# Starting credit of one on loop-carried semaphores in the RWKV pair loop and the expert loop

A Trainium2 kernel in raw Bass, reviewed for correctness before it was run.

## The reference

~~~python
import jax, jax.numpy as jnp
from jax import lax
import numpy as np
D_MODEL = 1024
BATCH = 1
SEQ = 512
DEPTH = 1
GRID_W = 64
CTX_LEN = 256
D_MIX = D_MODEL
EPS = 1e-6
ML_W = D_MIX // 2
ML_HEADS = 4
ML_DH = ML_W // ML_HEADS
ML_CHUNK = 64
CONV_W = 3
ML_COLS = 4 * ML_W + 4 * ML_HEADS
RW_W = D_MIX - ML_W
RW_DH = 64
RW_HEADS = RW_W // RW_DH
RW_LORA_W = 64
RW_LORA_A = 64
RW_LORA_G = 160
RW_LN_EPS = 64e-5
RW_COLS = 3 * RW_W + 2 * RW_LORA_W + 2 * RW_LORA_A + RW_LORA_G
RW_SPLITS = (RW_W, 2 * RW_W, 3 * RW_W, 3 * RW_W + 2 * RW_LORA_W, 3 * RW_W + 2 * RW_LORA_W + 2 * RW_LORA_A)
P_IN = ML_COLS + RW_COLS
N_EXPERTS = 16
EC_FACTOR = 2
D_EXPERT = 2816
kernel_name = "hybrid_mlstm_rwkv7_ecmoe_dit"
F32 = jnp.float32
def rmsnorm(x, g):
    xf = x.astype(F32)
    y = xf * lax.rsqrt(jnp.mean(xf * xf, axis=-1, keepdims=True) + EPS)
    return (y * g).astype(x.dtype)
def centred_dwconv(z, w, b):
    K = w.shape[0]
    p = K // 2
    T = z.shape[1]
    zp = jnp.pad(z, ((0, 0), (p, p), (0, 0)))
    out = zp[:, 0:T] * w[0]
    for i in range(1, K):
        out = out + zp[:, i:i + T] * w[i]
    return out + b
def token_shift(z, mu_prev, mu_next):
    prev = jnp.pad(z, ((0, 0), (1, 0), (0, 0)))[:, :-1]
    nxt = jnp.pad(z, ((0, 0), (0, 1), (0, 0)))[:, 1:]
    return z + mu_prev * (prev - z) + mu_next * (nxt - z)
def to_col_major(z, rows):
    B, T, C = z.shape
    return z.reshape(B, rows, GRID_W, C).transpose(0, 2, 1, 3).reshape(B, T, C)
def from_col_major(z, rows):
    B, T, C = z.shape
    return z.reshape(B, GRID_W, rows, C).transpose(0, 2, 1, 3).reshape(B, T, C)
def _chunks(a, nc):
    B, H, T = a.shape[:3]
    return jnp.moveaxis(a.reshape(B, H, nc, T // nc, *a.shape[3:]), 2, 0)
def mlstm_chunkwise(q, k, v, log_i, log_f, state):
    T = q.shape[2]
    L = ML_CHUNK
    nc = T // L
    causal = jnp.tril(jnp.ones((L, L), bool))
    def step(carry, inp):
        C, n, m = carry
        qb, kb, vb, li, lf = inp
        b = jnp.cumsum(lf, axis=-1)
        Dm = jnp.where(causal, b[..., :, None] - b[..., None, :] + li[..., None, :], -jnp.inf)
        inter = b + m[..., None]
        m_t = jnp.maximum(inter, jnp.max(Dm, axis=-1))
        Wts = jnp.exp(Dm - m_t[..., None]) * jnp.einsum('bhld,bhsd->bhls', qb, kb)
        w_inter = jnp.exp(inter - m_t)
        num = Wts @ vb + w_inter[..., None] * jnp.einsum('bhvk,bhlk->bhlv', C, qb)
        den = jnp.sum(Wts, axis=-1) + w_inter * jnp.einsum('bhk,bhlk->bhl', n, qb)
        h = num / jnp.maximum(jnp.abs(den), jnp.exp(-m_t))[..., None]
        bL = b[..., -1]
        dec = bL[..., None] - b + li
        m_new = jnp.maximum(bL + m, jnp.max(dec, axis=-1))
        wk = jnp.exp(dec - m_new[..., None])
        s_old = jnp.exp(bL + m - m_new)
        C_new = s_old[..., None, None] * C + jnp.einsum('bhl,bhlv,bhlk->bhvk', wk, vb, kb)
        n_new = s_old[..., None] * n + jnp.einsum('bhl,bhlk->bhk', wk, kb)
        return (C_new, n_new, m_new), h
    xs = (_chunks(q, nc), _chunks(k, nc), _chunks(v, nc), _chunks(log_i, nc), _chunks(log_f, nc))
    state, hs = lax.scan(step, state, xs)
    B, H, _, d = q.shape
    return jnp.moveaxis(hs, 0, 2).reshape(B, H, T, d), state
def mlstm_group(u, conv_w, conv_b, gate_b, norm_g, states):
    B, T, _ = u.shape
    u = u.astype(F32)
    zqk, zv, zo, zg = jnp.split(u, (2 * ML_W, 3 * ML_W, 4 * ML_W), axis=-1)
    qk = jax.nn.silu(centred_dwconv(zqk, conv_w, conv_b))
    heads = lambda a: a.reshape(B, T, ML_HEADS, ML_DH).transpose(0, 2, 1, 3)
    q = heads(qk[..., :ML_W])
    k = heads(qk[..., ML_W:]) * (ML_DH ** -0.5)
    v = heads(zv)
    g = (zg + gate_b).reshape(B, T, 4, ML_HEADS).transpose(2, 0, 3, 1)
    li_f, lf_f = g[0], jax.nn.log_sigmoid(g[1])
    li_b, lf_b = g[2], jax.nn.log_sigmoid(g[3])
    flip = lambda a: jnp.flip(a, axis=2)
    h_f, st_f = mlstm_chunkwise(q, k, v, li_f, lf_f, states[0])
    h_b, st_b = mlstm_chunkwise(flip(q), flip(k), flip(v), flip(li_b), flip(lf_b), states[1])
    h = h_f + flip(h_b)
    h = h * lax.rsqrt(jnp.mean(h * h, axis=-1, keepdims=True) + EPS) * norm_g.reshape(ML_HEADS, 1, ML_DH)
    h = h.transpose(0, 2, 1, 3).reshape(B, T, ML_W) * jax.nn.sigmoid(zo)
    return h, (st_f, st_b)
def rwkv7_scan(r, w, k, v, kk, a, S0, reverse):
    def step(S, inp):
        r_t, w_t, k_t, v_t, kk_t, a_t = inp
        sa = jnp.einsum('bhvk,bhk->bhv', S, -kk_t)
        S = S * w_t[:, :, None, :] + sa[..., None] * (kk_t * a_t)[:, :, None, :] + v_t[..., None] * k_t[:, :, None, :]
        return S, jnp.einsum('bhvk,bhk->bhv', S, r_t)
    xs = tuple(jnp.moveaxis(t, 1, 0) for t in (r, w, k, v, kk, a))
    S, ys = lax.scan(step, S0, xs, reverse=reverse)
    return jnp.moveaxis(ys, 0, 1), S
def rwkv_group(u, mu, w0, w_up, a0, a_up, g_up, k_k, k_a, r_k, ln_g, ln_b, states):
    B, T, _ = u.shape
    u = token_shift(u.astype(F32), mu[0], mu[1])
    r, k, v, wd, ad, gd = jnp.split(u, RW_SPLITS, axis=-1)
    wd = wd.reshape(B, T, 2, RW_LORA_W)
    ad = ad.reshape(B, T, 2, RW_LORA_A)
    log_w = -jax.nn.softplus(-(w0 + jnp.einsum('btjr,jrc->btjc', jnp.tanh(wd), w_up))) - 0.5
    decay = jnp.exp(-jnp.exp(log_w))
    a = jax.nn.sigmoid(a0 + jnp.einsum('btjr,jrc->btjc', ad, a_up))
    g = jax.nn.sigmoid(gd) @ g_up
    hd = lambda t: t.reshape(*t.shape[:-1], RW_HEADS, RW_DH)
    kk = hd(k * k_k)
    kk = kk / jnp.maximum(jnp.sqrt(jnp.sum(kk * kk, axis=-1, keepdims=True)), 1e-12)
    k_dir = hd(k[:, :, None] * (1 + (a - 1) * k_a))
    a, decay, r, v = hd(a), hd(decay), hd(r), hd(v)
    y_f, s_f = rwkv7_scan(r, decay[:, :, 0], k_dir[:, :, 0], v, kk, a[:, :, 0], states[0], False)
    y_b, s_b = rwkv7_scan(r, decay[:, :, 1], k_dir[:, :, 1], v, kk, a[:, :, 1], states[1], True)
    y = y_f + y_b
    mean = jnp.mean(y, axis=-1, keepdims=True)
    var = jnp.mean((y - mean) ** 2, axis=-1, keepdims=True)
    y = (y - mean) * lax.rsqrt(var + RW_LN_EPS) * hd(ln_g) + hd(ln_b)
    bonus = jnp.sum(jnp.sum(r[:, :, None] * k_dir * r_k, axis=-1, keepdims=True), axis=2) * v
    return (y + bonus).reshape(B, T, RW_W) * g, (s_f, s_b)
def expert_choice_ffn(h, router_w, w1, w3, w2):
    B, T, D = h.shape
    cap = EC_FACTOR * T // N_EXPERTS
    aff = jax.nn.softmax((h @ router_w).astype(F32), axis=-1)
    gate, idx = lax.top_k(jnp.swapaxes(aff, 1, 2), cap)
    xs = jax.vmap(lambda hb, ib: hb[ib])(h, idx)
    hid = jax.nn.silu(jnp.einsum('becd,edf->becf', xs, w1)) * jnp.einsum('becd,edf->becf', xs, w3)
    ys = jnp.einsum('becf,efd->becd', hid, w2) * gate[..., None].astype(h.dtype)
    return jax.vmap(lambda yb, ib: jnp.zeros((T, D), yb.dtype).at[ib.reshape(-1)].add(yb.reshape(-1, D)))(ys, idx)
def mlstm_zero_state(B):
    z = (jnp.zeros((B, ML_HEADS, ML_DH, ML_DH), F32), jnp.zeros((B, ML_HEADS, ML_DH), F32), jnp.zeros((B, ML_HEADS), F32))
    return (z, z)
def rwkv_zero_state(B):
    S = jnp.zeros((B, RW_HEADS, RW_DH, RW_DH), F32)
    return (S, S)
def setup_inputs(seed: int = 0) -> dict:
    key = jax.random.key(seed)
    ks = iter(jax.random.split(key, 40))
    nrm = lambda shape, s: jax.random.normal(next(ks), shape, F32) * s
    L = DEPTH
    f_bias = jnp.linspace(3.0, 6.0, ML_HEADS, dtype=F32)
    zb = jnp.zeros((ML_HEADS,), F32)
    gate_base = jnp.concatenate([zb, f_bias, zb, f_bias])
    return {
        "x": nrm((BATCH, SEQ, D_MODEL), 1.0),
        "c": nrm((BATCH, D_MODEL), 1.0),
        "ctx": nrm((BATCH, CTX_LEN, D_MODEL), 1.0),
        "c_ctx": nrm((D_MODEL,), 1.0),
        "mod_w": nrm((L, D_MODEL, 6 * D_MODEL), 0.5 * D_MODEL ** -0.5),
        "mod_b": nrm((L, 6 * D_MODEL), 0.02),
        "norm1_g": 1.0 + nrm((L, D_MODEL), 0.05),
        "w_in": nrm((L, D_MODEL, P_IN), D_MODEL ** -0.5),
        "ml_conv_w": nrm((L, CONV_W, 2 * ML_W), CONV_W ** -0.5),
        "ml_conv_b": nrm((L, 2 * ML_W), 0.02),
        "ml_gate_b": gate_base + nrm((L, 4 * ML_HEADS), 0.1),
        "ml_norm_g": 1.0 + nrm((L, ML_W), 0.05),
        "rw_mu": jax.random.uniform(next(ks), (L, 2, RW_COLS), F32, 0.05, 0.45),
        "rw_w0": jnp.linspace(-6.0, 1.0, RW_W, dtype=F32) + nrm((L, 2, RW_W), 0.1),
        "rw_w_up": nrm((L, 2, RW_LORA_W, RW_W), 0.1 * RW_LORA_W ** -0.5),
        "rw_a0": nrm((L, 2, RW_W), 0.1),
        "rw_a_up": nrm((L, 2, RW_LORA_A, RW_W), 0.1 * RW_LORA_A ** -0.5),
        "rw_g_up": nrm((L, RW_LORA_G, RW_W), RW_LORA_G ** -0.5),
        "rw_k_k": 0.85 + nrm((L, RW_W), 0.05),
        "rw_k_a": 1.0 + nrm((L, RW_W), 0.05),
        "rw_r_k": nrm((L, RW_HEADS, RW_DH), 0.1),
        "rw_ln_g": 1.0 + nrm((L, RW_W), 0.05),
        "rw_ln_b": nrm((L, RW_W), 0.02),
        "w_out": nrm((L, D_MIX, D_MODEL), D_MIX ** -0.5),
        "norm2_g": 1.0 + nrm((L, D_MODEL), 0.05),
        "router_w": nrm((L, D_MODEL, N_EXPERTS), D_MODEL ** -0.5),
        "exp_w1": nrm((L, N_EXPERTS, D_MODEL, D_EXPERT), D_MODEL ** -0.5),
        "exp_w3": nrm((L, N_EXPERTS, D_MODEL, D_EXPERT), D_MODEL ** -0.5),
        "exp_w2": nrm((L, N_EXPERTS, D_EXPERT, D_MODEL), D_EXPERT ** -0.5),
        "final_g": 1.0 + nrm((D_MODEL,), 0.05),
    }
def reference(x, c, ctx, c_ctx, mod_w, mod_b, norm1_g, w_in, ml_conv_w, ml_conv_b, ml_gate_b, ml_norm_g,
              rw_mu, rw_w0, rw_w_up, rw_a0, rw_a_up, rw_g_up, rw_k_k, rw_k_a, rw_r_k, rw_ln_g, rw_ln_b,
              w_out, norm2_g, router_w, exp_w1, exp_w3, exp_w2, final_g):
    B, n, _ = x.shape
    rows = n // GRID_W
    h, hc = x, ctx
    for l in range(DEPTH):
        last = l == DEPTH - 1
        m_lat = (jax.nn.silu(c) @ mod_w[l] + mod_b[l])[:, None, :]
        m_ctx = (jax.nn.silu(c_ctx) @ mod_w[l] + mod_b[l])[None, None, :]
        sh1, sc1, g1, sh2, sc2, g2 = jnp.split(m_lat, 6, axis=-1)
        csh1, csc1, cg1, csh2, csc2, cg2 = jnp.split(m_ctx, 6, axis=-1)
        u_c = (rmsnorm(hc, norm1_g[l]) * (1 + csc1) + csh1) @ w_in[l]
        u_l = (rmsnorm(h, norm1_g[l]) * (1 + sc1) + sh1) @ w_in[l]
        ml_args = (ml_conv_w[l], ml_conv_b[l], ml_gate_b[l], ml_norm_g[l])
        rw_args = (rw_mu[l], rw_w0[l], rw_w_up[l], rw_a0[l], rw_a_up[l], rw_g_up[l], rw_k_k[l], rw_k_a[l],
                   rw_r_k[l], rw_ln_g[l], rw_ln_b[l])
        ml_c, ml_st = mlstm_group(u_c[..., :ML_COLS], *ml_args, mlstm_zero_state(B))
        rw_c, rw_st = rwkv_group(u_c[..., ML_COLS:], *rw_args, rwkv_zero_state(B))
        ml_l, _ = mlstm_group(u_l[..., :ML_COLS], *ml_args, ml_st)
        rw_l, _ = rwkv_group(to_col_major(u_l[..., ML_COLS:], rows), *rw_args, rw_st)
        rw_l = from_col_major(rw_l, rows)
        mix_l = jnp.concatenate([ml_l, rw_l], axis=-1).astype(h.dtype) @ w_out[l]
        h = h + g1 * mix_l
        h = h + g2 * expert_choice_ffn(rmsnorm(h, norm2_g[l]) * (1 + sc2) + sh2, router_w[l], exp_w1[l], exp_w3[l], exp_w2[l])
        if not last:
            mix_c = jnp.concatenate([ml_c, rw_c], axis=-1).astype(hc.dtype) @ w_out[l]
            hc = hc + cg1 * mix_c
            hc = hc + cg2 * expert_choice_ffn(rmsnorm(hc, norm2_g[l]) * (1 + csc2) + csh2, router_w[l], exp_w1[l], exp_w3[l], exp_w2[l])
    return rmsnorm(h, final_g)
_drawn_inputs = setup_inputs
def setup_inputs(seed=0):
    import zlib
    import numpy as np
    out = dict(_drawn_inputs(seed))
    spreads = {}
    factors = {'mod_b': 3.11,
     'norm1_g': 4.067,
     'ml_conv_b': 64.0,
     'ml_norm_g': 7.904,
     'rw_w_up': 8.0,
     'rw_a0': 8.0,
     'rw_a_up': 8.0,
     'rw_k_k': 14.944,
     'rw_k_a': 4.091,
     'rw_ln_g': 7.755,
     'rw_ln_b': 64.0,
     'norm2_g': 5.322}
    for name, (base, spread) in spreads.items():
        noise = np.random.default_rng([zlib.crc32(name.encode()), seed]).standard_normal(out[name].shape)
        drawn = base * np.exp(spread * noise) if base else spread * noise
        out[name] = __import__('jax').numpy.asarray(drawn.astype(out[name].dtype))
    for name, factor in factors.items():
        out[name] = (out[name] * factor).astype(out[name].dtype)
    return out
~~~

## The kernel before

This version passed the check below.

Parts that the change does not touch are left out, as marked.

~~~python
from contextlib import ExitStack
import concourse.bass as bass
from concourse import mybir
F32 = mybir.dt.float32
ALU = mybir.AluOpType
ACT = mybir.ActivationFunctionType
X = mybir.AxisListType.X
P = 128
D = 1024
KD = D // P
TL, TC = 512, 256
TT = TL + TC
NL, NC = TL // P, TC // P
GW = 64
GR = TL // GW
EPS = 1e-6
MLW, MLH = 512, 4
MLD = MLW // MLH
RWW, RWH, RWD = 512, 8, 64
PAIRS = RWH // 2
L = 64
CC, CL = TC // L, TL // L
CH = CC + CL
LN_EPS = 64e-5
E_HALF = 0.6065306597126334
NE, CAP, DE = 16, 64, 2816
FE = DE // P
NEG = -1.0
VECS = {}
# ... lines 30 to 42 left out
class Space:
# ... lines 44 to 46 left out
    def sb(self, name, shape, dt=F32):
        return self.ctx.enter_context(self.nc.sbuf_tensor(name, shape, dt))
    def ps(self, name, shape, dt=F32):
        return self.ctx.enter_context(self.nc.psum_tensor(name, shape, dt))
    def sem(self, name):
        h = self.nc.alloc_semaphore(name)
# ... lines 53 to 67 left out
def front(nc, t, keep, ms, Q):
    with ExitStack() as ctx:
        m = Space(nc, ctx)
        SLOTS = 3
# ... lines 72 to 95 left out
        vec_zero, ident_ok, vec_T, cols_ok = m.sem("vec_zero"), m.sem("ident_ok"), m.sem("vec_T"), m.sem("cols_ok")
        silu_ok, s1_ok, bsrc_ok, bT = m.sem("silu_ok"), m.sem("s1_ok"), m.sem("bsrc_ok"), m.sem("bT")
        sq_ok, root_ok, xs_ok = m.sem("sq_ok"), m.sem("root_ok"), m.sem("xs_ok")
        rstd_ok = m.sem("rstd_ok")
# ... lines 100 to 184 left out
        def _(pe):
# ... lines 186 to 190 left out
            last.then_inc(vec_T, 1)
            pe.wait_ge(silu_ok, 1)
            for n in range(12):
                pe.wait_ge(ring_in[n % SLOTS], 16 * (n // SLOTS + 1))
# ... lines 195 to 234 left out
        def _(a):
            a.wait_ge(cols_ok, 1)
            a.activation(csil[:, 0, :], cv("c", 0, 8), ACT.Silu)
            a.activation(csil[:, 1, :], cv("c_ctx", 0, 8), ACT.Silu).then_inc(silu_ok, 1)
            for i in range(NL + NC):
                a.wait_ge(x_in, 16 * (NL + NC))
# ... lines 241 to 296 left out
        def _(v):
# ... lines 298 to 326 left out
            for i, (kind, j, n, c0, w) in enumerate(tasks):
                b0, b1 = two_banks(i)
                if kind in "qk":
# ... lines 330 to 333 left out
                    for s0, src, n_ in segs:
                        A = acc[:, nst % 3, s0:s0 + n_]
# ... lines 336 to 338 left out
                elif kind == "rw":
# ... lines 340 to 344 left out
                    for s0, n_, d0 in segs:
                        A, Z = dst[:, d0:d0 + n_], z[:, s0:s0 + n_]
# ... lines 347 to 351 left out
def mlstm(nc, t, keep):
    with ExitStack() as ctx:
        m = Space(nc, ctx)
        rows = keep["gate_rows"]
        R = 36
# ... lines 357 to 359 left out
        B = m.sb("cum_log_f", [R, TT])
        A = m.sb("log_weight", [R, TT])
        M = m.sb("running_max", [R, TT])
# ... lines 363 to 368 left out
        W = m.sb("weights", [P, 2, 2, NC + NL, TL])
# ... lines 370 to 394 left out
        NK = NC + NL
# ... lines 396 to 414 left out
        def _(pe):
# ... lines 416 to 426 left out
            def scores(h):
                for kt in range(NK):
# ... lines 429 to 431 left out
                    pe.matmul(st[:, n % 2, :], keep["mk"][:, h, kt * P:(kt + 1) * P] if kt < NC else
                              keep["mk"][:, h, TC + (kt - NC) * P:TC + (kt - NC + 1) * P],
                              keep["mq"][:, h, :], start=True, stop=True).then_inc(st_mm, 1)
            def values(h):
                pe.wait_ge(w_ok, 2 * NK * (h + 1))
                if h >= 1:
# ... lines 438 to 451 left out
            for h in range(MLH):
                if h + 1 < MLH:
                    neg_max(h + 1)
                    scores(h + 1)
                values(h)
            for h in range(MLH):
                pe.wait_ge(norm_ok, 1)
# ... lines 459 to 484 left out
        def _(v):
# ... lines 486 to 496 left out
            F_, BW = slice(0, 4), slice(32, 36)
# ... lines 498 to 507 left out
            link(nc.vector.tensor_copy(acol[:].rearrange("p a b -> p (a b)"), hp[:, 0, 0:NK * R]))
            v.sem_inc(acols_ok, 1)
            def exponents(h):
                for kt in range(NK):
# ... lines 512 to 570 left out
def rwkv(nc, t, keep):
    with ExitStack() as ctx:
        m = Space(nc, ctx)
        rw, rg, col = keep["rw"], keep["rg"], keep["col"]
        LV = 6
# ... lines 576 to 592 left out
        BK = [m.sb(f"bk{d}", [P, CH, 2, L]) for d in range(2)]
        KR = [m.sb(f"kr{d}", [P, CH, 2, L]) for d in range(2)]
        GB = [[m.sb(f"gram{d}{h}", [P, CH, 3, L]) for h in range(2)] for d in range(2)]
        SV = [[m.sb(f"sav{d}{h}", [P, CH, L]) for h in range(2)] for d in range(2)]
        RU = [m.sb(f"ru{d}", [P, CH, 2, L]) for d in range(2)]
# ... lines 598 to 600 left out
        PT, S, DG = Xi, C0, C1
# ... lines 602 to 606 left out
        NB = 6
# ... lines 608 to 617 left out
        NG = len(groups)
        NLOAD = 4
# ... lines 620 to 654 left out
        def _(g):
            link = Chain(g, sem("pool_chain"))
            ps_ = nc.gpsimd
            def sel(o, pat, base, cm, op=ALU.is_ge):
                link(ps_.affine_select(out=o, in_=o, compare_op=op, fill=0.0, base=base, pattern=pat, channel_multiplier=cm))
            link(ps_.memset(gm[:], 1.0))
            link(ps_.memset(lm[:], 0.0))
            link(ps_.memset(reset[:], 1.0))
            link(ps_.memset(reset[:].rearrange("p (c l) -> p c l", l=L)[:, :, 0:1], 0.0))
            link(ps_.memset(bones[:], 0.0))
            link(ps_.memset(lneps[:], LN_EPS))
            for h in range(2):
                link(ps_.memset(bones[half(h), half(h)], 1.0))
                hs_ = half(h)
                sel(gm[hs_, 0, 0:L], [[1, L]], -1, -1)
                sel(gm[hs_, 0, L:P], [[1, L]], 0, -1)
                sel(gm[hs_, 1, 0:L], [[-1, L]], -1, 1)
                sel(gm[hs_, 1, L:P], [[-1, L]], 0, 1)
                for l in range(LV):
                    b = 1 << l
                    n = L // (2 * b)
                    for d in range(2):
                        v_ = lm[hs_, d, l, :].rearrange("p (j s b) -> p j s b", j=n, s=2)[:, :, 1 - d, :]
                        link(ps_.memset(v_, 1.0))
                        sel(v_, [[-2 * b, n], [0, b]], -b * d, 1)
                        sel(v_, [[2 * b, n], [0, b]], b - 1 + b * d, -1)
                link(ps_.tensor_copy(i2[hs_, :], ident[hs_, hs_]))
            g.wait_ge(lw_in, 16 * NLOAD)
            ps_.memset(sc[:], 0.0).then_inc(cst, 1)
            g.wait_ge(pcs, 1)
            with g.Fori(0, PAIRS) as it:
                g.wait_ge(sem("pass_done"), it)
                ps_.tensor_copy(sc[:].rearrange("p (a n) -> p a n", a=1), pc[:, bass.ds(it, 1), :])
                one = lambda a: a.rearrange("p (a n) -> p a n", a=1)
                ps_.tensor_copy(wus[:], wup[:, bass.ds(it * P, P)])
                ps_.tensor_copy(aus[:], aup[:, bass.ds(it * P, P)])
                ps_.tensor_copy(gus[:, 0, :], gup[:, 0, bass.ds(it * P, P)])
                ps_.tensor_copy(gus[0:32, 1, :], gup[0:32, 1, bass.ds(it * P, P)])
                ps_.tensor_copy(one(vs[:]), rw[:, bass.ds(it + 8, 1), :]).then_inc(sem("pair_in"), 1)
                for l in range(LV):
                    for gi, (d, q) in enumerate(groups):
                        C = (C0, C1)[l % 2][d]
                        if l == 0:
                            for h in range(2):
                                g.wait_ge(sem("v_G"), it * per["G"] + 6 * d + 3 * h + q + 1)
                            if gi == 0:
                                g.wait_ge(sem("prep_used"), 2 * it + 2)
                        elif l >= 2:
                            g.wait_ge(sem("mm_P"), it * per["P"] + NG * (l - 2) + gi + 1)
                        else:
                            pass
                        for h in range(2):
                            last = ps_.tensor_tensor(C[half(h), cs(q), :], GB[d][h][half(h), cs(q), 0, :],
                                                     lm[half(h), d, l, :].unsqueeze(1).to_broadcast([L, 4, L]), ALU.mult)
                        last.then_inc(sem("C"), 1)
                for d in range(2):
                    g.wait_ge(sem("mm_P"), (it + 1) * per["P"])
                    ps_.tensor_tensor(DG[d][:], i2[:].unsqueeze(1).to_broadcast([P, CH, L]),
                                      ecl[:, d, :].unsqueeze(2).to_broadcast([P, CH, L]), ALU.mult).then_inc(sem("DG"), 1)
        @block.tensor
        def _(pe):
            pe.wait_ge(cst, 1)
            pe.wait_ge(tanh_ok, 1)
            with pe.Fori(0, PAIRS) as it:
                def W(name, n, cnt):
                    pe.wait_ge(sem(name), it * n + cnt)
                    pe.sem_inc(sem("passed"), 1)
                def done(last, name):
                    last.then_inc(sem(name), 1)
                def claim(stage, i):
                    n = place[(stage, i)]
                    if n >= NB:
                        st_, j = seq[n - NB]
                        for e in takers[st_]:
                            W(f"{e}_{st_}", per[st_], j + 1)
                W("pair_in", 1, 1)
                W("pass_done", 1, 0)
                W("kk_sq", 1, 1)
                pe.matmul(ps[:, 4, :], bones[:], T2[0][:, 0:512], start=True, stop=True)
                done(pe.matmul(ps[:, 5, 0:TC], bones[:], T2[0][:, 512:TT], start=True, stop=True), "mm_ss")
                for d in range(2):
                    if d == 1:
                        W("lora_out", 2, 1)
                    for j, wsl in enumerate((wus, aus)):
                        for b_, (c0, c1) in enumerate(((0, 512), (512, TT))):
                            last = pe.matmul(ps[:, 2 * j + b_, 0:c1 - c0], wsl[half(d), :], rw[half(d), 12 + j, c0:c1], start=True, stop=True)
                    done(last, "mm_lora")
                pe.matmul(ps[:, 7, :], gus[:, 0, :], rg[:, 0, :], start=True, stop=False)
                done(pe.matmul(ps[:, 7, :], gus[0:32, 1, :], rg[0:32, 1, :], start=False, stop=True), "mm_gate")
                W("lora_out", 2, 2)
                W("ss_out", 1, 1)
                for i in range(3):
                    claim("VT", i)
                    for c in range(4):
                        last = pe.transpose(at("VT", i)[0:L, c * P:(c + 1) * P], vs[:, (4 * i + c) * L:(4 * i + c + 1) * L], ident[:])
                    done(last, "mm_VT")
                for d in range(2):
                    W("prep", 2, d + 1)
                    for i in range(6):
                        h, q = i // 3, i % 3
                        claim("G", 6 * d + i)
                        w = 1 if q == 0 else 2
                        for c in range(4):
                            cc = 4 * q + c
                            last = pe.matmul(at("G", 6 * d + i)[:, c * P:c * P + w * L], BK[d][half(h), cc, :, :],
                                             KR[d][half(h), cc, 0:w, :], start=True, stop=True)
                        done(last, "mm_G")
# ... lines 762 to 791 left out
                for l in range(1, LV):
                    C = (C0, C1)[l % 2]
# ... lines 794 to 858 left out
        def _(a):
# ... lines 860 to 863 left out
            with a.Fori(0, PAIRS) as it:
                def W(name, n, cnt):
                    a.wait_ge(sem(name), it * n + cnt)
                def done(last, name):
                    last.then_inc(sem(name), 1)
# ... lines 869 to 929 left out
                    a.copy(SV[d][0][0:64, cs(q), :], src[0:64, :, L:P])
                    done(a.copy(SV[d][1][64:P, cs(q), :], src[64:P, :, L:P]), "a_M3")
                for i, (d, q) in enumerate(groups):
                    W("mm_M5", NG, i + 1)
                    done(a.copy(RU[d][:, cs(q), 1, :], at("M5", i)[:, 0:4 * L].rearrange("p (c l) -> p c l", l=L)), "a_M5")
                W("mm_Y", 1, 1)
                done(a.copy(ytile, ps[:, 6, :]), "y_out")
                W("ycent", 1, 1)
                done(a.activation(ysqt, yctr, ACT.Square), "ysq")
                W("mm_var", 1, 1)
                done(a.activation(yrt, ps[:, 1, :], ACT.Sqrt, scale=1.0 / RWD, bias=lneps[:, 0:1]), "yroot")
        @block.vector
        def _(v):
            vv = nc.vector
            v.wait_ge(cst, 1)
            def c_(name, j0, n=PAIRS):
                tile, at_, _ = VECS[name]
                return col[:, tile, at_ + j0:at_ + j0 + n]
            pch = Chain(v, sem("pack_chain"))
            for j in range(2):
                vv.tensor_copy(pc[:, :, j], c_("rw_w0", 4 * j))
                vv.tensor_copy(pc[:, :, 2 + j], c_("rw_a0", 4 * j))
            vv.tensor_copy(pc[:, :, 4], c_("rw_k_k", 0))
            vv.tensor_copy(pc[:, :, 5], c_("rw_k_a", 0))
            vv.tensor_scalar(pc[:, :, 6], c_("rw_k_a", 0), -1.0, 1.0, ALU.mult, ALU.add)
            vv.tensor_copy(pc[:, :, 7], c_("rw_r_k", 0))
            vv.tensor_copy(pc[:, :, 8], c_("rw_ln_g", 0))
            vv.memset(pc[:, :, 10:12], 0.0)
            pch(vv.tensor_copy(pc[:, :, 9], c_("rw_ln_b", 0)))
            v.sem_inc(pcs, 1)
            with v.Fori(0, PAIRS) as it:
                link = Chain(v, sem("dve_chain"), it * RW_LINKS)
                def W(name, n, cnt):
                    v.wait_ge(sem(name), it * n + cnt)
                def done(last, name):
                    last.then_inc(sem(name), 1)
                def rk(off):
                    return rw[:, bass.ds(it + off, 1), :]
                one = lambda a: a.rearrange("p (a n) -> p a n", a=1)
                W("pair_in", 1, 1)
                link(vv.tensor_scalar(one(kk[:]), rk(4), sc[:, 4:5], None, ALU.mult))
                done(vv.tensor_tensor(T2[0], kk[:], kk[:], ALU.mult), "kk_sq")
                W("ss_out", 1, 1)
                link(vv.tensor_scalar(T3[0], T3[0], 1e-12, None, ALU.max))
                link(vv.reciprocal(T3[0], T3[0]))
                link(vv.tensor_tensor(kk[:], kk[:], T3[0], ALU.mult))
                W("mm_ss", 1, 1)
                for d in range(2):
                    W("lora_out", 2, d + 1)
                    link(vv.tensor_scalar(T0[d], T0[d], -E_HALF, None, ALU.mult))
                    done(vv.tensor_tensor_scan(T2[d], reset[:], T0[d], 0.0, ALU.mult, ALU.add), "decay_sum")
                    W("decay_sum", 2, d + 1)
                    t2c = T2[d].rearrange("p (c l) -> p c l", l=L)
                    if d == 0:
                        done(vv.tensor_tensor(T3[0], T2[0], T0[0], ALU.subtract), "decay_ex")
                        E1, E2, E3 = T3[0], T4[0], T2[0]
                    else:
                        link(vv.tensor_tensor(T4[1].rearrange("p (c l) -> p c l", l=L), t2c[:, :, L - 1:L].to_broadcast([P, CH, L]), t2c, ALU.subtract))
                        done(vv.tensor_tensor(T0[1], T4[1], T0[1], ALU.add), "decay_ex")
                        E1, E2, E3 = T4[1], T3[1], T2[1]
                    c3 = lambda a: a.rearrange("p (c l) -> p c l", l=L)
# ... lines 991 to 1003 left out
                    done(last, "prep")
                    v.sem_inc(sem("prep_used"), 1)
                for d in range(2):
                    for i in range(6):
# ... lines 1008 to 1058 left out
                done(vv.tensor_tensor(keep["mo"][:, bass.ds(it, 1), :].rearrange("p a (r c) -> p (a c) r", r=GR),
                                      yctr.rearrange("p (c r) -> p c r", r=GR), ps[:, 7, :].rearrange("p (c r) -> p c r", r=GR), ALU.mult), "pass_done")
                assert link.n == RW_LINKS, link.n
def experts(nc, t, out, keep):
    with ExitStack() as ctx:
        m = Space(nc, ctx)
        SLOTS, OUTW = 6, 2
        FCH = 6
        STEPS = 2 * FCH
        LOADS = 3 * STEPS
# ... lines 1069 to 1073 left out
        sel = h2T[:].rearrange("p k n -> p (k n)").rearrange("p (t n) -> p t n", t=NL)
        rwt = m.sb("router_w_sb", [P, KD, NE])
        yacc = (keep["mq"], keep["mo"])
        xs = m.sb("tokens_of_pair", [P, KD, P])
        hidT = m.sb("hidden_T", [P, FE, CAP])
        sg = m.sb("silu_out", [64, 2, 512])
        hid = m.sb("hidden", [64, 2, 512])
        ys = m.sb("expert_out", [P, D])
        selT = m.sb("weighted_selection", [P, TL])
        affb = m.sb("gate_bcast", [P, TL])
        small = m.sb("small", [P, 8, NL])
        aff = m.sb("affinity", [P, NL, NE])
        affT = m.sb("affinity_T", [NE, TL])
        work = m.sb("topk_work", [NE, TL])
        pos = m.sb("slot_of_token", [NE, TL])
        top8 = m.sb("top8", [NE, 8])
        oner = affb[0:NE, :]
        posc = m.sb("slot_column", [P, NL, NE])
        iot = ys[:, 0:CAP + 1].bitcast(mybir.dt.int32)
        iof = m.sb("iota_f", [P, CAP + 1])
        pcur = m.sb("pair_rows_now", [NE, P])
        brs = hidT[:].rearrange("p f n -> p (f n)")[0:44, 0:8 * P].rearrange("p (j n) -> p j n", j=8)
        ps = m.ps("moe_psum", [P, 8, 512])
        HB, TB, YB, MB = (0, 1), 2, (3, 4), (5, 6, 7)
        sems = {}
        def sem(name):
            if name not in sems:
                sems[name] = m.sem("e_" + name)
            return sems[name]
        ident = keep["ident"]
        ring_in = [m.sem(f"expert_in{i}") for i in range(SLOTS)]
        wo_in, x_in, rt_in, slot_free, out_s = sem("wo_in"), sem("x_in"), sem("router_in"), sem("slot_free"), sem("stored")
        def slot(n):
            return ring[:, (n + OUTW) % SLOTS, :]
        def width(j):
            return 512 if j < FCH - 1 else DE - 512 * (FCH - 1)
        loads = []
        for s_ in range(STEPS + 1):
            if s_ < STEPS:
                loads += [("w1", s_), ("w3", s_)]
            if s_ >= 1:
                loads += [("w2", s_ - 1)]
        assert len(loads) == LOADS and LOADS % SLOTS == 0
        index = {x: n for n, x in enumerate(loads)}
        block = ctx.enter_context(nc.Block())
        wo_v = t["w_out"][0].rearrange("(k p) n -> p k n", p=P)
        @block.sync
        def _(sp):
            for i in range(OUTW):
                sp.dma_start(ring[:, i, :].rearrange("p (k n) -> p k n", k=KD), wo_v[:, :, i * 512:(i + 1) * 512]).then_inc(wo_in, 16)
            sp.dma_start(h1[:], t["x"][0].rearrange("(t p) d -> p t d", p=P)).then_inc(x_in, 16)
            sp.dma_start(rwt[:], t["router_w"][0].rearrange("(k p) e -> p k e", p=P)).then_inc(rt_in, 16)
            with sp.Fori(0, NE // 2) as it:
                for n, (kind, s_) in enumerate(loads):
                    e, j = s_ // FCH, s_ % FCH
                    w = width(j)
                    sp.wait_ge(slot_free, it * LOADS + n + 1)
                    if kind == "w2":
                        src = t["exp_w2"][0, bass.ds(it * 2 + e, 1), j * 512:j * 512 + w, :].rearrange("a (f p) n -> p (a f) n", p=P)
                        dst = slot(n)[:, 0:(w // P) * D].rearrange("p (f n) -> p f n", n=D)
                    else:
# ... lines 1135 to 1150 left out
        def _(pe):
            pe.sem_inc(slot_free, SLOTS - OUTW)
            pe.wait_ge(sem("consts"), 1)
            for i in range(3):
# ... lines 1155 to 1157 left out
                last.then_inc(sem("bcast_mm"), 1)
            pe.wait_ge(sem("bcast_ok"), 3)
            pe.wait_ge(wo_in, 16 * OUTW)
            for tt in range(NL):
                for hf in range(2):
                    for f in range(8):
                        src = (keep["mq"], keep["mo"])[f // 4]
                        last = pe.matmul(ps[:, 2 * tt + hf, :], src[:, f % 4, tt * P:(tt + 1) * P],
                                         ring[:, hf, f * 512:(f + 1) * 512], start=(f == 0), stop=(f == 7))
                    last.then_inc(sem("mix_mm"), 1)
            for k in range(KD):
                pe.wait_ge(sem("h2_ok"), NL)
                for tt in range(NL):
                    last = pe.transpose(ps[:, k, tt * P:(tt + 1) * P], h2[:, tt, k * P:(k + 1) * P], ident[:])
                last.then_inc(sem("h2T_mm"), 1)
            pe.wait_ge(sem("h2T_ok"), KD)
            pe.wait_ge(rt_in, 16)
            for tt in range(NL):
                for k in range(KD):
                    last = pe.matmul(ps[:, 0, tt * NE:(tt + 1) * NE], h2T[:, k, tt * P:(tt + 1) * P], rwt[:, k, :], start=(k == 0), stop=(k == KD - 1))
            last.then_inc(sem("logit_mm"), 1)
            pe.wait_ge(sem("aff_ok"), 1)
            for tt in range(NL):
                last = pe.transpose(ps[0:NE, 1, tt * P:(tt + 1) * P], aff[:, tt, :], ident[:])
            last.then_inc(sem("affT_mm"), 1)
            pe.wait_ge(sem("pos_ok"), 1)
            for tt in range(NL):
                last = pe.transpose(ps[:, 2, tt * NE:(tt + 1) * NE], pos[:, tt * P:(tt + 1) * P], ident[0:NE, 0:NE])
            last.then_inc(sem("pos_mm"), 1)
            pe.wait_ge(sem("sel_ok"), NL)
            with pe.Fori(0, NE // 2) as it:
                def W(name, n, cnt):
                    pe.wait_ge(sem(name), it * n + cnt)
                for b in range(2):
                    W("acc_ok", 8, 0)
                    for k in range(4 * b, 4 * b + 4):
                        for tt in range(NL):
                            last = pe.matmul(ps[:, MB[b], (k % 4) * P:(k % 4 + 1) * P], h2[:, tt, k * P:(k + 1) * P],
                                             sel[:, tt, bass.ds(it * P, P)], start=(tt == 0), stop=(tt == NL - 1))
                    last.then_inc(sem("gather_mm"), 1)
                W("pcur_ok", 1, 1)
                pe.matmul(ps[:, MB[2], :], pcur[:], affT[:], start=True, stop=True).then_inc(sem("gate_mm"), 1)
                W("gate_ok", 1, 1)
                pe.matmul(ps[:, MB[2], :], pcur[:], pos[:], start=True, stop=True).then_inc(sem("slot_mm"), 1)
                W("xs_ok", 2, 2)
                def up(s_):
                    e, j = s_ // FCH, s_ % FCH
                    w = width(j)
                    n1, n3 = index[("w1", s_)], index[("w3", s_)]
                    W("silu_ok", STEPS, s_ - 1) if s_ >= 2 else W("silu_ok", STEPS, 0)
                    W("hid_ok", STEPS, s_ - 1) if s_ >= 2 else W("hid_ok", STEPS, 0)
                    for n in (n1, n3):
                        pe.wait_ge(ring_in[(n + OUTW) % SLOTS], (it * (LOADS // SLOTS) + n // SLOTS + 1) * 16)
                    for k in range(KD):
                        for i, n in enumerate((n1, n3)):
                            last = pe.matmul(ps[64 * i:64 * i + 64, HB[s_ % 2], 0:w], xs[:, k, 64 * e:64 * e + 64],
                                             slot(n)[:, k * w:(k + 1) * w], start=(k == 0), stop=(k == KD - 1))
                            if k == KD - 1 and i == 0:
                                last.then_inc(slot_free, 1)
                    last.then_inc(slot_free, 1)
                def turn(s_):
                    j = s_ % FCH
                    W("hid_ok", STEPS, s_ + 1)
                    W("hidT_ok", STEPS, s_)
                    pe.sem_inc(sem("passed"), 1)
                    for f in range(width(j) // P):
                        last = pe.transpose(ps[:, TB, f * CAP:(f + 1) * CAP], hid[:, s_ % 2, f * P:(f + 1) * P], ident[0:64, 0:64])
                    last.then_inc(sem("hidT_mm"), 1)
                def down(s_):
                    e, j = s_ // FCH, s_ % FCH
                    n = index[("w2", s_)]
                    W("hidT_ok", STEPS, s_ + 1)
                    if j == 0:
                        W("ys_ok", 2, e)
                    pe.wait_ge(ring_in[(n + OUTW) % SLOTS], (it * (LOADS // SLOTS) + n // SLOTS + 1) * 16)
                    for f in range(width(j) // P):
                        for hf in range(2):
                            last = pe.matmul(ps[64 * hf:64 * hf + 64, YB[e], :], hidT[:, 4 * j + f, :],
                                             slot(n)[:, f * D + hf * 512:f * D + hf * 512 + 512],
                                             start=(j == 0 and f == 0), stop=(j == FCH - 1 and f == 1))
                    last.then_inc(slot_free, 1)
                up(0)
                for s_ in range(1, STEPS):
                    up(s_)
                    turn(s_ - 1)
                    down(s_ - 1)
                turn(STEPS - 1)
                down(STEPS - 1)
                W("ys_ok", 2, 2)
                W("selT_ok", 1, 1)
                for i in range(8):
                    if i >= 3:
                        W("acc_ok", 8, i - 2)
                    pe.matmul(ps[:, MB[i % 3], :], selT[:, (i // 2) * P:(i // 2 + 1) * P], ys[:, (i % 2) * 512:(i % 2) * 512 + 512],
                              start=True, stop=True).then_inc(sem("scatter_mm"), 1)
            pe.wait_ge(sem("acc_ok"), 8 * (NE // 2))
            for i in range(2):
                pe.wait_ge(sem("brs_ok"), 4 + i)
                for j in range(8):
                    last = pe.matmul(ps[:, 2 * i + j // 4, (j % 4) * P:(j % 4 + 1) * P], brs[:, j, :], keep["brow"][:, :], start=True, stop=True)
                last.then_inc(sem("bcast_mm"), 1)
        @block.scalar
        def _(a):
            a.wait_ge(sem("h1_ok"), 2 * NL)
            for tt in range(NL):
                if tt:
                    a.wait_ge(sem("square"), tt)
                a.activation(h2[:, 0, :], h1[:, tt, :], ACT.Square, accum_out=small[:, 0, tt:tt + 1]).then_inc(sem("square"), 1)
            a.wait_ge(sem("square"), NL)
            a.activation(small[:, 1, :], small[:, 0, :], ACT.Sqrt, scale=1.0 / D, bias=keep["eps"][:, 0:1]).then_inc(sem("root"), 1)
            for k in range(KD):
                a.wait_ge(sem("h2T_mm"), k + 1)
                a.copy(h2T[:, k, :], ps[:, k, :]).then_inc(sem("h2T_ok"), 1)
            a.wait_ge(sem("max_ok"), 1)
            for tt in range(NL):
                last = a.activation(aff[:, tt, :], ps[:, 0, tt * NE:(tt + 1) * NE], ACT.Exp, bias=small[:, 3, tt:tt + 1], accum_out=small[:, 4, tt:tt + 1])
            last.then_inc(sem("exp_ok"), 1)
            with a.Fori(0, NE // 2) as it:
                def W(name, n, cnt):
                    a.wait_ge(sem(name), it * n + cnt)
                for b in range(2):
                    W("gather_mm", 2, b + 1)
                    W("hidT_mm", STEPS, 0)
                    a.copy(xs[:, 4 * b:4 * b + 4, :], ps[:, MB[b], :].rearrange("p (k n) -> p k n", k=4)).then_inc(sem("xs_ok"), 1)
                W("gate_mm", 1, 1)
                a.copy(affb[:], ps[:, MB[2], :]).then_inc(sem("gate_ok"), 1)
                def silu(s_):
                    w = width(s_ % FCH)
                    pe_done = index[("w3", s_)] + 1
                    a.wait_ge(slot_free, it * LOADS + SLOTS + pe_done)
                    if s_ >= 2:
                        W("hid_ok", STEPS, s_ - 1)
                    else:
                        W("hid_ok", STEPS, 0)
                    a.activation(sg[:, s_ % 2, 0:w], ps[0:64, HB[s_ % 2], 0:w], ACT.Silu).then_inc(sem("silu_ok"), 1)
                def turned(s_):
                    j = s_ % FCH
                    n = width(j) // P
                    W("hidT_mm", STEPS, s_ + 1)
                    if s_ >= FCH:
                        a.wait_ge(slot_free, it * LOADS + SLOTS + index[("w2", s_ - FCH)] + 1)
                    a.copy(hidT[:, 4 * j:4 * j + n, :], ps[:, TB, 0:n * CAP].rearrange("p (f n) -> p f n", n=CAP)).then_inc(sem("hidT_ok"), 1)
                def expert_out(e):
                    a.wait_ge(slot_free, it * LOADS + SLOTS + index[("w2", FCH * e + FCH - 1)] + 1)
                    W("scatter_mm", 8, 0)
                    a.copy(ys[64 * e:64 * e + 64, 0:512], ps[0:64, YB[e], :])
                    a.copy(ys[64 * e:64 * e + 64, 512:D], ps[64:P, YB[e], :]).then_inc(sem("ys_ok"), 1)
                silu(0)
                for s_ in range(1, STEPS):
                    silu(s_)
# ... lines 1308 to 1320 left out
        def _(v):
# ... lines 1322 to 1337 left out
            for tt in range(NL):
                for hf in range(2):
# ... lines 1340 to 1342 left out
                    vv.tensor_tensor(h1[:, tt, c], h1[:, tt, c], h2[:, tt, c], ALU.add).then_inc(sem("h1_ok"), 1)
            v.sem_inc(slot_free, OUTW)
            v.wait_ge(sem("root"), 1)
            link(vv.reciprocal(small[:, 2, :], small[:, 1, :]))
            for tt in range(NL):
                link(vv.scalar_tensor_tensor(h2[:, tt, :], h1[:, tt, :], small[:, 2, tt:tt + 1], bc[:, 1, :], ALU.mult, ALU.mult))
                vv.tensor_tensor(h2[:, tt, :], h2[:, tt, :], bc[:, 2, :], ALU.add).then_inc(sem("h2_ok"), 1)
            v.wait_ge(sem("logit_mm"), 1)
            vv.tensor_reduce(small[:, 3, :], ps[:, 0, 0:NL * NE].rearrange("p (t e) -> p t e", e=NE), X, ALU.max, negate=True).then_inc(sem("max_ok"), 1)
            v.wait_ge(sem("exp_ok"), 1)
            link(vv.reciprocal(small[:, 7, :], small[:, 4, :]))
            vv.tensor_tensor(aff[:], aff[:], small[:, 7, :].unsqueeze(2).to_broadcast([P, NL, NE]), ALU.mult).then_inc(sem("aff_ok"), 1)
            v.wait_ge(sem("affT_mm"), 1)
            link(vv.tensor_copy(affT[:], ps[0:NE, 1, :]))
            for r in range(CAP // 8):
                src = affT if r == 0 else work
                link(vv.max(top8[:], src[:]))
                link(vv.match_replace(work[:], top8[:], src[:], -1.0))
            link(vv.tensor_scalar(work[:], work[:], 0.0, None, ALU.is_lt))
            link(vv.tensor_tensor_scan(pos[:], oner[:], work[:], 0.0, ALU.mult, ALU.add))
            link(vv.tensor_tensor(pos[:], pos[:], work[:], ALU.mult))
            vv.tensor_scalar(pos[:], pos[:], -1.0, None, ALU.add).then_inc(sem("pos_ok"), 1)
            v.wait_ge(sem("pos_mm"), 1)
            link(vv.tensor_copy(posc[:].rearrange("p t e -> p (t e)"), ps[:, 2, 0:NL * NE]))
            for tt in range(NL):
                vv.tensor_tensor(sel[:, tt, :].rearrange("p (e j) -> p e j", e=NE), iof[:, 0:CAP].unsqueeze(1).to_broadcast([P, NE, CAP]),
                                 posc[:, tt, :].unsqueeze(2).to_broadcast([P, NE, CAP]), ALU.is_equal).then_inc(sem("sel_ok"), 1)
            for hf in range(2):
                last = vv.memset(yacc[hf][:], 0.0)
            link(last)
            with v.Fori(0, NE // 2) as it:
                def W(name, n, cnt):
                    v.wait_ge(sem(name), it * n + cnt)
                W("slot_mm", 1, 0)
                for e in range(2):
                    last = vv.tensor_copy(pcur[:, 64 * e:64 * e + 64], ident[0:NE, bass.ds(it * 2 + e, 1)].to_broadcast([NE, 64]))
                last.then_inc(sem("pcur_ok"), 1)
                W("slot_mm", 1, 1)
                W("gate_ok", 1, 1)
                vv.scalar_tensor_tensor(selT[:], ps[:, MB[2], :], iof[:, CAP:CAP + 1], affb[:], ALU.is_equal, ALU.mult).then_inc(sem("selT_ok"), 1)
                for s_ in range(STEPS):
                    w = width(s_ % FCH)
                    W("silu_ok", STEPS, s_ + 1)
                    if s_ >= 2:
                        W("hidT_mm", STEPS, s_ - 1)
                    vv.tensor_tensor(hid[:, s_ % 2, 0:w], sg[:, s_ % 2, 0:w], ps[64:P, HB[s_ % 2], 0:w], ALU.mult).then_inc(sem("hid_ok"), 1)
                for i in range(8):
                    W("scatter_mm", 8, i + 1)
                    y = yacc[i % 2][:, i // 2, :]
                    vv.tensor_tensor(y, y, ps[:, MB[i % 3], :], ALU.add).then_inc(sem("acc_ok"), 1)
            for i in range(2):
                v.wait_ge(sem("bcast_mm"), 3 + i)
                select(24 + 8 * i)
                take_bcast(i, i, 4 + i)
            v.wait_ge(sem("acc_ok"), 8 * (NE // 2))
            v.wait_ge(sem("bcast_ok"), 5)
            for tt in range(NL):
                for hf in range(2):
                    c = slice(hf * 512, hf * 512 + 512)
                    link(vv.tensor_tensor(yacc[hf][:, tt, :], yacc[hf][:, tt, :], bc[:, 0, c], ALU.mult))
                    last = vv.tensor_tensor(h1[:, tt, c], h1[:, tt, c], yacc[hf][:, tt, :], ALU.add)
                last.then_inc(sem("final_h"), 1)
            v.wait_ge(sem("root"), 2)
            link(vv.reciprocal(small[:, 7, :], small[:, 6, :]))
            for tt in range(NL):
                vv.scalar_tensor_tensor(h1[:, tt, :], h1[:, tt, :], small[:, 7, tt:tt + 1], bc[:, 1, :], ALU.mult, ALU.mult).then_inc(sem("out_ok"), 1)
RW_LINKS = 26
NVEC = len(VECS) + 2
def build(nc, t, out):
    with ExitStack() as ctx:
        m = Space(nc, ctx)
        keep = {
            "ident": m.sb("ident", [P, P]),
            "eps": m.sb("eps", [P, 1]),
            "col": m.sb("columns", [P, 2, P]),
            "brow": m.sb("bcast_rows", [44, P]),
            "mq": m.sb("mlstm_q_then_out", [P, 4, TL]),
            "mo": m.sb("mlstm_o_then_rwkv_out", [P, NL, MLW]),
        }
        with ExitStack() as mid:
            mm = Space(nc, mid)
            keep["rw"] = mm.sb("rwkv_in", [P, 14, TT])
            keep["rg"] = mm.sb("rwkv_gate_in", [P, 2, TL])
            with ExitStack() as mlc:
                ml = Space(nc, mlc)
# ... lines 1428 to 1434 left out
_INS = ["x", "c", "ctx", "c_ctx", "mod_w", "mod_b", "norm1_g", "w_in", "ml_conv_w", "ml_conv_b", "ml_gate_b", "ml_norm_g",
        "rw_mu", "rw_w0", "rw_w_up", "rw_a0", "rw_a_up", "rw_g_up", "rw_k_k", "rw_k_a", "rw_r_k", "rw_ln_g", "rw_ln_b",
        "w_out", "norm2_g", "router_w", "exp_w1", "exp_w3", "exp_w2", "final_g"]
def kernel(**inputs):
# ... lines 1439 to 1443 left out
    for name in _INS:
        a = np.ascontiguousarray(inputs[name])
        arrays[f"in_{name}_dram"] = a
        t[name] = nc.dram_tensor(f"in_{name}_dram", a.shape, mybir.dt.from_np(a.dtype), kind="ExternalInput").ap()
    out = nc.dram_tensor("out_0_dram", (1, TL, D), F32, kind="ExternalOutput").ap()
# ... lines 1449 to 1452 left out
~~~

## The change

Several waits inside the hardware loops compare against a count of zero on the first trip. The change gives each such semaphore one increment before its loop, issued by the engine that later increments it, and raises every wait on it by one. In the RWKV phase this covers `pass_done`. In the expert phase a table `AHEAD` lists the names per producing engine, and the helper `W` adds one for any name in `one_more`.

~~~diff
--- before.py
+++ after.py
@@ -682,9 +682,9 @@
             g.wait_ge(lw_in, 16 * NLOAD)
             ps_.memset(sc[:], 0.0).then_inc(cst, 1)
             g.wait_ge(pcs, 1)
             with g.Fori(0, PAIRS) as it:
-                g.wait_ge(sem("pass_done"), it)
+                g.wait_ge(sem("pass_done"), it + 1)
                 ps_.tensor_copy(sc[:].rearrange("p (a n) -> p a n", a=1), pc[:, bass.ds(it, 1), :])
                 one = lambda a: a.rearrange("p (a n) -> p a n", a=1)
                 ps_.tensor_copy(wus[:], wup[:, bass.ds(it * P, P)])
                 ps_.tensor_copy(aus[:], aup[:, bass.ds(it * P, P)])
@@ -727,9 +727,9 @@
                         st_, j = seq[n - NB]
                         for e in takers[st_]:
                             W(f"{e}_{st_}", per[st_], j + 1)
                 W("pair_in", 1, 1)
-                W("pass_done", 1, 0)
+                W("pass_done", 1, 1)
                 W("kk_sq", 1, 1)
                 pe.matmul(ps[:, 4, :], bones[:], T2[0][:, 0:512], start=True, stop=True)
                 done(pe.matmul(ps[:, 5, 0:TC], bones[:], T2[0][:, 512:TT], start=True, stop=True), "mm_ss")
                 for d in range(2):
@@ -956,8 +956,9 @@
             vv.tensor_copy(pc[:, :, 8], c_("rw_ln_g", 0))
             vv.memset(pc[:, :, 10:12], 0.0)
             pch(vv.tensor_copy(pc[:, :, 9], c_("rw_ln_b", 0)))
             v.sem_inc(pcs, 1)
+            v.sem_inc(sem("pass_done"), 1)
             with v.Fori(0, PAIRS) as it:
                 link = Chain(v, sem("dve_chain"), it * RW_LINKS)
                 def W(name, n, cnt):
                     v.wait_ge(sem(name), it * n + cnt)
@@ -1100,8 +1101,10 @@
             if name not in sems:
                 sems[name] = m.sem("e_" + name)
             return sems[name]
         ident = keep["ident"]
+        AHEAD = {"pe": ("gather_mm", "slot_mm", "hidT_mm", "scatter_mm"), "act": ("silu_ok", "hidT_ok", "ys_ok"), "dve": ("hid_ok", "acc_ok")}
+        one_more = set(sum(AHEAD.values(), ()))
         ring_in = [m.sem(f"expert_in{i}") for i in range(SLOTS)]
         wo_in, x_in, rt_in, slot_free, out_s = sem("wo_in"), sem("x_in"), sem("router_in"), sem("slot_free"), sem("stored")
         def slot(n):
             return ring[:, (n + OUTW) % SLOTS, :]
@@ -1184,11 +1187,13 @@
             for tt in range(NL):
                 last = pe.transpose(ps[:, 2, tt * NE:(tt + 1) * NE], pos[:, tt * P:(tt + 1) * P], ident[0:NE, 0:NE])
             last.then_inc(sem("pos_mm"), 1)
             pe.wait_ge(sem("sel_ok"), NL)
+            for name in AHEAD["pe"]:
+                pe.sem_inc(sem(name), 1)
             with pe.Fori(0, NE // 2) as it:
                 def W(name, n, cnt):
-                    pe.wait_ge(sem(name), it * n + cnt)
+                    pe.wait_ge(sem(name), it * n + cnt + (name in one_more))
                 for b in range(2):
                     W("acc_ok", 8, 0)
                     for k in range(4 * b, 4 * b + 4):
                         for tt in range(NL):
@@ -1249,9 +1254,9 @@
                     if i >= 3:
                         W("acc_ok", 8, i - 2)
                     pe.matmul(ps[:, MB[i % 3], :], selT[:, (i // 2) * P:(i // 2 + 1) * P], ys[:, (i % 2) * 512:(i % 2) * 512 + 512],
                               start=True, stop=True).then_inc(sem("scatter_mm"), 1)
-            pe.wait_ge(sem("acc_ok"), 8 * (NE // 2))
+            pe.wait_ge(sem("acc_ok"), 8 * (NE // 2) + 1)
             for i in range(2):
                 pe.wait_ge(sem("brs_ok"), 4 + i)
                 for j in range(8):
                     last = pe.matmul(ps[:, 2 * i + j // 4, (j % 4) * P:(j % 4 + 1) * P], brs[:, j, :], keep["brow"][:, :], start=True, stop=True)
@@ -1271,11 +1276,13 @@
             a.wait_ge(sem("max_ok"), 1)
             for tt in range(NL):
                 last = a.activation(aff[:, tt, :], ps[:, 0, tt * NE:(tt + 1) * NE], ACT.Exp, bias=small[:, 3, tt:tt + 1], accum_out=small[:, 4, tt:tt + 1])
             last.then_inc(sem("exp_ok"), 1)
+            for name in AHEAD["act"]:
+                a.sem_inc(sem(name), 1)
             with a.Fori(0, NE // 2) as it:
                 def W(name, n, cnt):
-                    a.wait_ge(sem(name), it * n + cnt)
+                    a.wait_ge(sem(name), it * n + cnt + (name in one_more))
                 for b in range(2):
                     W("gather_mm", 2, b + 1)
                     W("hidT_mm", STEPS, 0)
                     a.copy(xs[:, 4 * b:4 * b + 4, :], ps[:, MB[b], :].rearrange("p (k n) -> p k n", k=4)).then_inc(sem("xs_ok"), 1)
@@ -1369,11 +1376,13 @@
                                  posc[:, tt, :].unsqueeze(2).to_broadcast([P, NE, CAP]), ALU.is_equal).then_inc(sem("sel_ok"), 1)
             for hf in range(2):
                 last = vv.memset(yacc[hf][:], 0.0)
             link(last)
+            for name in AHEAD["dve"]:
+                v.sem_inc(sem(name), 1)
             with v.Fori(0, NE // 2) as it:
                 def W(name, n, cnt):
-                    v.wait_ge(sem(name), it * n + cnt)
+                    v.wait_ge(sem(name), it * n + cnt + (name in one_more))
                 W("slot_mm", 1, 0)
                 for e in range(2):
                     last = vv.tensor_copy(pcur[:, 64 * e:64 * e + 64], ident[0:NE, bass.ds(it * 2 + e, 1)].to_broadcast([NE, 64]))
                 last.then_inc(sem("pcur_ok"), 1)
@@ -1393,9 +1402,9 @@
             for i in range(2):
                 v.wait_ge(sem("bcast_mm"), 3 + i)
                 select(24 + 8 * i)
                 take_bcast(i, i, 4 + i)
-            v.wait_ge(sem("acc_ok"), 8 * (NE // 2))
+            v.wait_ge(sem("acc_ok"), 8 * (NE // 2) + 1)
             v.wait_ge(sem("bcast_ok"), 5)
             for tt in range(NL):
                 for hf in range(2):
                     c = slice(hf * 512, hf * 512 + 512)
~~~

## The check

The check is the build for the chip, then a run in the instruction-level simulator with its race detector on. The run must end, and the outputs must be finite and agree with the reference within bounds. The ways it can end:

A. it passes
B. a data race: two accesses to the same memory (SBUF, PSUM or DRAM) that nothing orders, a PSUM bank conflict among them
C. a semaphore race: a wait that different increments can meet, or an increment or clear that is not ordered with a wait and can change what the wait sees
D. deadlock or hang: instructions wait on each other for ever, whether the build finds the cycle, the simulator stops, or the run times out
E. NaN or inf turns up in an output or on the way
F. wrong values: finite, but they differ from the reference by more than the check allows
G. a read of memory that was never written or still holds another tile's data, or an access out of bounds
H. the build refuses the kernel: no space, an operand or instruction that the hardware rules do not allow, or a check of the builder such as low-precision accumulation
I. the chip stops the program with an error

## The review, before the run

The change moves no data access. It passes if every biased semaphore gets exactly one extra increment, every wait on it rises by exactly one, and no engine waits for a credit that its producer issues too late.

**RWKV, `pass_done`.**
- The vector engine issues `v.sem_inc(sem("pass_done"), 1)` before its `Fori`, then one increment at the end of each trip. After trip `it` the value is it + 2.
- Pool waits `it + 1` and PE waits `W("pass_done", 1, 1)`, also it + 1. On trip 0 the credit meets both. On trip 1 they need 2, which only trip 0's last multiply supplies. This is the old ordering shifted by one.
- The credit comes right after `pcs`, which Pool already awaits, and DVE needs only `cst` before it. Pool sets `cst` before its loop, so no cycle arises.
- A `pass_done` wait in the omitted ScalarE or DVE lines would now be one too weak. The visible ScalarE lines and both ends of the DVE loop hold none. The first shared buffers of a new pass are reached through `pair_in` and `mm_ss`, which follow the corrected waits.

**Experts, who increments.**
- PE's `gather_mm`, `slot_mm`, `hidT_mm` and `scatter_mm` are incremented only by PE matmuls and transposes.
- ScalarE's `silu_ok`, `hidT_ok` and `ys_ok` come only from its activations and copies.
- DVE's `hid_ok` and `acc_ok` come only from its tensor ops.
- Each credit precedes its engine's loop increments in program order, so no threshold can be met by two unordered increments. `slot_free` already mixes `sem_inc` with `then_inc` on PE.

**Experts, counts.**
- `gather_mm`: ScalarE needs 2·it + b + 2. PE supplies the credit plus two per trip.
- `slot_mm`: DVE needs it + 1 before overwriting `pcur`, and it + 2 before reading the slot rows. At it = 0 these are the credit, then the second bank-7 matmul.
- `hidT_mm` and `hidT_ok`: twelve per trip plus one. `turn(0)` waits 12·it + 1 and `down(s)` waits 12·it + s + 2.
- `silu_ok` and `hid_ok`: `up(s)` for s ≥ 2 waits 12·it + s, which means s − 1 real completions this trip, as before.
- `ys_ok`: 2·it + e + 1 before the first down matmul, 2·it + 3 before the scatter.
- `scatter_mm` and `acc_ok`: eight per trip plus one. `W("acc_ok", 8, i - 2)` still frees the bank used three scatters earlier.
- Both waits after the loops become `8 * (NE // 2) + 1` = 65, and the total is 1 + 64.
- `xs_ok`, `pcur_ok`, `gate_mm`, `gate_ok` and `selT_ok` are absent from `one_more`, get no credit, and stay consistent.

**Deadlock at entry.** PE reaches its credits after `sel_ok`, which DVE gives before its own loop. DVE's credits follow the `yacc` memsets and need nothing from PE's loop. ScalarE's follow `exp_ok`. Every producer therefore reaches its credits without waiting on another engine's loop.

**Memory.** The credits are sequencer increments and by themselves do not prove earlier engine work complete. None needs to: the same waits were trivially true on trip 0 before. Later trips require the same producing instructions, so PSUM bank reuse and the `hid`, `hidT`, `ys` and `xs` buffers keep their ordering.

**Build.** `(name in one_more)` is a Python bool added to a loop expression, which behaves as 0 or 1. `sum(AHEAD.values(), ())` joins tuples correctly. The loop variable `name` does not disturb the parameter of `W`. No tile or new semaphore name is added, and values stay small (97 at most for the biased ones). Shapes, dtypes and numerics are untouched.

**Least trust.** An unshifted direct wait on a biased name in the omitted lines, `pass_done` on ScalarE first. In the expert phase the sync engine's visible loop paces itself on `slot_free`, and every visible direct wait on a biased name was updated.

A 88%, B 3%, C 4%, D 3%, E 0%, F 1%, G 0%, H 1%, I 0%.

Forecast: A

## The result

The version passed the check.

## Which parts matter

Each of these was run through the same check:

- the change without its part at lines 1188 to 1253 (from `with pe.Fori(0, NE // 2) as it:`) of the kernel before: deadlocked ("DeadlockException: Deadlock detected! / simulate(): machine quiescent with 14 timeline(s) still parked — deadlock: /   core 0 I-5912: parked on SemWait { wait: SyncWait { sync_type: semaphore, id: 109, ant_name: Some("e_slot_free"), wait_mode: sem_ge_reg, wait_value: None, wait_reg: Some("SP_tmp_5909") }, receive_overhead_ns: 0 }")
- the change without its part at lines 1275 to 1277 (from `with a.Fori(0, NE // 2) as it:`) of the kernel before: failed with a data race ("PsumBankConflict: PSUM bank conflict (core 0): PE WRITE(moe_psum) and the earlier Activation READ(moe_psum) both use PSUM bank 5, partitions 0-31, and nothing orders them: the earlier instruction is Activation instruction #650 and engine PE is only synchronized with Activation instructions through #649. Two engines may not access one 2048-byte PSUM bank within the same 32-partition quadrant at the same time, reads included and whether or not their bytes overlap (here partitions 0-127 on Activation and 0-127 on PE): the bank is one single-ported RAM per p")
- the change without its part at lines 1373 to 1397 (from `with v.Fori(0, NE // 2) as it:`) of the kernel before: deadlocked ("DeadlockException: Deadlock detected! / simulate(): machine quiescent with 6 timeline(s) still parked — deadlock: /   core 0 I-5912: parked on SemWait { wait: SyncWait { sync_type: semaphore, id: 109, ant_name: Some("e_slot_free"), wait_mode: sem_ge_reg, wait_value: None, wait_reg: Some("SP_tmp_5909") }, receive_overhead_ns: 0 }")

## Why

The change touches only semaphore counts. It holds where each biased semaphore gains one increment and every wait on it rises by one. Three runs, each leaving out one engine's part in the expert loop, show what half of that balance does.

**PE's part left out (deadlock).** This removes PE's credits, its shifted `W` and its shifted `acc_ok` wait after the loop, while ScalarE and DVE keep their shifted waits. On the first trip DVE's first wait, `W("slot_mm", 1, 0)`, needs 1. PE's `slot_mm` increment stands behind `W("pcur_ok", 1, 1)` on PE, and DVE gives `pcur_ok` only after that wait. So PE is held at `pcur_ok` by DVE, and DVE at `slot_mm` by PE. ScalarE's `W("hidT_mm", STEPS, 0)` also needs 1, from a `turn` that PE issues after `W("xs_ok", 2, 2)`. The printed waiter, `e_slot_free` with a register named `SP_tmp_5909`, fits the sync engine: all but the first six loads wait for slots that PE frees in `up` and `down`. That reading follows from code order, since the message prints only one of 14 parked timelines.

**DVE's part left out (deadlock).** `acc_ok` gets no credit, yet PE's first loop wait, `W("acc_ok", 8, 0)`, now needs 1. DVE increments `acc_ok` only in the last loop of its trip, and by code order it does not get there. With its shift gone, DVE passes the first `slot_mm` wait at zero and the second on PE's credit, and stops at `W("gate_ok", 1, 1)`, which ScalarE gives only after PE's gather and `gate_mm`.

**ScalarE's part left out (race).** PE still credits `gather_mm`, so ScalarE's unshifted `W("gather_mm", 2, b + 1)` needs 1 for the first bank and the credit meets it. The copy into `xs` from `MB[0]`, bank 5, can then run before PE's gather writes that bank. The message names that bank, an Activation read and a PE write with nothing ordering them. Past that race, `W("silu_ok", STEPS, 0)` in `up(0)` would need a credit that ScalarE no longer gives; that run stopped earlier, so this is not run.

**With everything in place.**
- `gather_mm` must reach 2·it + b + 2 before the `xs` copy, so the credit alone no longer suffices.
- `slot_mm` must reach it + 1 before `pcur` is overwritten and it + 2 before `selT` is formed.
- `hid`, `hidT`, `sg` and `ys` keep their old distances, because `W` adds one to the wait and the credit adds one to the value.
- `acc_ok` ends at 1 + 64, and both waits after the loop ask for `8 * (NE // 2) + 1`. Asking for 64 would accept one accumulation too few (not run).
- No engine needs another's loop before giving its credits: PE's follow `sel_ok`, ScalarE's `exp_ok`, and DVE's the `yacc` memsets.

**`pass_done`.** DVE adds the credit after `pcs` and one per trip. Pool waits `it + 1` and PE `W("pass_done", 1, 1)`, so trip 1 needs 2, which the last multiply of trip 0 supplies. No run leaves this part out; leaving Pool's wait unshifted would let Pool load the next pair's constants before DVE has finished the current pair (not run).

The evidence does not settle whether each credit must come from the producing engine, nor which of the two shifted waits after the loop is essential.

## On a chip

A semaphore increment that the sequencer executes is not by itself a sign that earlier engine work has finished, as the Trainium skill's PSUM page says, so on a chip ScalarE's credits can arrive while its earlier instructions are still in flight. By the code this should do no harm, because the visible waits that a credit alone now meets asked for zero before and gave no protection either; no chip run is shown.

## The review in hindsight

The forecast was right. The deciding steps were the check that each biased name has one producing engine whose credit comes first in program order, and the count of thresholds such as "ScalarE needs 2·it + b + 2".

The runs bear out two of its points. "Every producer therefore reaches its credits without waiting on another engine's loop" names what is lost when the PE or DVE part is absent: the waits then depend on increments from inside the loop. The `gather_mm` count marks where the run without ScalarE's part raced on bank 5.

Its doubt about an unshifted wait in omitted lines was fair, and the pass gives no sign of one. Its argument for `pass_done` agrees with the result, though no run isolates it.

## What to carry to other kernels

When a semaphore is given a starting credit of one that is to leave the old ordering as it was, list every wait on it across all engines, helper functions and code after the loop, and raise each by exactly one. A raised wait without its credit deadlocked here; a credit without its raised wait let a consumer read a PSUM bank before the producer wrote it. Place the credits before the loop, where their engine needs nothing from another engine's loop.
